# A change to a kernel

A Trainium2 kernel in raw Bass for eight cores. Each change is traced through the code before it is run; then its result is given, and at the end why.

## The inputs

From the reference program:

~~~python
D_MODEL = 1024
BATCH = 1
SEQ = 1024
DEPTH = 1
HEAD_DIM = 64
N_Q_HEADS = 8
N_KV_HEADS = 2
Q_PER_KV = N_Q_HEADS // N_KV_HEADS
ATTN_WIDTH = N_Q_HEADS * HEAD_DIM
KV_WIDTH = N_KV_HEADS * HEAD_DIM
WINDOW = 128
BLOCK = 128
N_BUCKETS = 32
MAX_DISTANCE = 128
CONV_WIDTH = D_MODEL - ATTN_WIDTH
CONV_GROUPS = 8
CONV_K = 3
IN_PROJ_WIDTH = ATTN_WIDTH + 2 * KV_WIDTH + 3 * CONV_WIDTH
D_FF = -(-8 * D_MODEL // (3 * 256)) * 256
N_MOD = 6
EPS = 1e-6
NEG_INF = -1e30
kernel_name = "hymba_swa_sink_shortconv_adaln_block"
_drawn_inputs = setup_inputs
def setup_inputs(seed: int = 0) -> dict:
    key = jax.random.key(seed)
    ks = jax.random.split(key, 20)
    f32 = jnp.float32
    n = lambda k, shape, scale: (jax.random.normal(k, shape, f32) * scale)
    return {
        "x": n(ks[0], (BATCH, SEQ, D_MODEL), 1.0),
        "c": n(ks[1], (BATCH, D_MODEL), 1.0),
        "rel_bias": n(ks[2], (N_BUCKETS, N_Q_HEADS), 0.5),
        "w_ada": n(ks[3], (DEPTH, D_MODEL, N_MOD * D_MODEL), D_MODEL ** -0.5),
        "b_ada": n(ks[4], (DEPTH, N_MOD * D_MODEL), 0.01),
        "g_norm1": 1.0 + n(ks[5], (DEPTH, D_MODEL), 0.02),
        "w_in": n(ks[6], (DEPTH, D_MODEL, IN_PROJ_WIDTH), D_MODEL ** -0.5),
        "sinks": n(ks[7], (DEPTH, N_Q_HEADS), 1.0),
        "conv_w": n(ks[8], (DEPTH, CONV_K, CONV_WIDTH), CONV_K ** -0.5),
        "g_attn_out": 1.0 + n(ks[9], (DEPTH, ATTN_WIDTH), 0.02),
        "g_conv_out": 1.0 + n(ks[10], (DEPTH, CONV_WIDTH), 0.02),
        "w_out": n(ks[11], (DEPTH, D_MODEL, D_MODEL), D_MODEL ** -0.5),
        "g_norm2": 1.0 + n(ks[12], (DEPTH, D_MODEL), 0.02),
        "w_gu": n(ks[13], (DEPTH, D_MODEL, 2 * D_FF), D_MODEL ** -0.5),
        "w_down": n(ks[14], (DEPTH, D_FF, D_MODEL), D_FF ** -0.5),
        "g_final": 1.0 + n(ks[15], (D_MODEL,), 0.02),
    }
def setup_inputs(seed=0):
    import zlib
    import numpy as np
    out = dict(_drawn_inputs(seed))
    spreads = {}
    factors = {'b_ada': 3.245,
     'g_norm1': 3.761,
     'sinks': 29.827,
     'g_attn_out': 69.672,
     'g_conv_out': 68.246,
     'g_norm2': 14.32,
     'g_final': 21.585}
    for name, (base, spread) in spreads.items():
        noise = np.random.default_rng([zlib.crc32(name.encode()), seed]).standard_normal(out[name].shape)
        drawn = base * np.exp(spread * noise) if base else spread * noise
        out[name] = __import__('jax').numpy.asarray(drawn.astype(out[name].dtype))
    for name, factor in factors.items():
        out[name] = (out[name] * factor).astype(out[name].dtype)
    return out
~~~

## The kernel

This version passes the check below. Parts that the changes do not touch are left out, as marked.

~~~python
from contextlib import ExitStack
import concourse.bass as bass
from concourse import mybir
CORES = 8
P = 128
SEQ = 1024
D = 1024
HEAD = 64
HQ = 8
HKV = 2
G = HQ // HKV
ATTN = HQ * HEAD
KVW = HKV * HEAD
CONV = D - ATTN
# ... lines 15 to 21 left out
MASKED = -1e30
KC = D // P
HALF = 512
CC = CONV // P
AC = ATTN // P
# ... lines 27 to 32 stand in the diff
V_GATTN = 3 * KC
V_GCONV = V_GATTN + AC
V_TAPS = V_GCONV + CC
V_BIAS = V_TAPS + TAPS * CC
V_SINK = V_BIAS + 4 * KC
V_SHIFT_BIAS, V_SCALE_BIAS = V_BIAS, V_BIAS + 2 * KC
V_THERE = V_SINK + HQ
V_COLS = V_THERE + 2
SLOTS = 6
SLOT = KC * HALF
GATE_AFTER = (5, 8)
# ... lines 44 to 52 stand in the diff
N_CHUNKS = len(ORDER)
AT = {chunk: n for n, chunk in enumerate(ORDER)}
C_KV, C_Q = AT["kv",], AT["q",]
C_CONV = [AT["conv", n] for n in range(3)]
C_WO = [AT["wo", half] for half in range(2)]
WD_CHUNKS = [(half, first, (2,) * ((min(KC, FC - first)) // 2)) for half in range(2) for first in range(0, FC, KC)]
WD_CHUNKS[-1] = (*WD_CHUNKS[-1][:2], (2, 2, 1, 1))
PARTS = [1] * N_CHUNKS
for _chunk, _parts in (*((("mod", i), MOD_BLOCKS) for i in range(2 * PAIRS)),
                       (("gu", 0), 4), (("gu", 1), 2), (("gu", FG - 2), 2), (("gu", FG - 1), 2)):
    PARTS[AT[_chunk]] = _parts
for _n, (_, _, _tiles) in enumerate(WD_CHUNKS):
    PARTS[AT["wd", _n]] = len(_tiles)
PT = 2
PG = KC // PT
PLAIN = 2
PIECES = [(AT["gu", n], q * PARTS[AT["gu", n]] // PG, PT * q, PT) for n in range(FG) for q in range(PG)]
DOWN_FIRST = len(PIECES)
DOWN_PIECES = []
# ... lines 72 to 81 left out
X2_SUMS = 6
# ... lines 83 to 88 left out
def hymba_block(nc, xs, cols, rowvecs, bias_tables, w_mod, w_gate, w_kv, w_q,
                w_conv, w_out, w_gu, w_down, out):
    ctx = ExitStack()
    with ctx:
        def sb(name, shape, dt=F32, stack=ctx):
            return stack.enter_context(nc.sbuf_tensor(name, shape, dt))
# ... lines 95 to 97 left out
        x2 = sb("x2", [P, 2, D])
# ... lines 99 to 101 left out
        row = sb("row", [P, 3, D])
        col = sb("col", [P, V_COLS])
        ident = sb("ident", [P, P])
        ones = sb("ones", [P, P])
        condz = sb("condz", [P, KC, 32])
        mod = sb("mod", [P, 2, 2, KC])
        sumsq = sb("sumsq", [P, 9])
        mean4 = sb("mean4", [P, 3])
        inv = sb("inv", [P, 6])
# ... lines 111 to 119 left out
        x1 = sb("x1", [P, D])
# ... lines 121 to 123 left out
        with ExitStack() as fa:
            xT = sb("xT", [P, KC, TOK], F32, fa)
            hT = sb("hT", [P, KC, TOK], F32, fa)
            bias = sb("bias", [P, HQ, TOK], F32, fa)
            with ExitStack() as fx:
                xn = sb("xn", [P, 2, D], F32, fx)
            s = sb("s", [P, HKV, G, TOK], F32, fa)
            pT = sb("pT", [P, HKV, 2, G, P], F32, fa)
            qT = sb("qT", [P, AC, P], F32, fa)
            kz = sb("kz", [P, HKV, TOK], F32, fa)
            vtok = sb("vtok", [P, 2, KVW], F32, fa)
            gate_c = sb("gate_c", [P, 2, TC], F32, fa)
            u = sb("u", [P, 2, TC], F32, fa)
            y = sb("y", [P, 2, P], F32, fa)
            conv = sb("conv", [P, CC, P], F32, fa)
# ... lines 139 to 144 stand in the diff
            act = sb("act", [P, 2, FC, P], F32R, fb)
            act_last = sb("act_last", [P, PLAIN, P], F32, fb)
            hid = sb("hid", [P, 2, 2 * P], F32, fb)
        x2g = x1n
        def flat(ap):
            return ap.rearrange("p a b -> p (a b)")
        stage = ring[:, SLOTS - 1, :]
# ... lines 152 to 173 stand in the diff
        loaded = [[sem(f"loaded{b}_{part}") for part in range(4)] for b in range(SLOTS)]
        def slot(n):
            return ring[:, n % SLOTS, :]
        def mod_block(i, b):
            return slot(AT["mod", i])[:, b * D:(b + 1) * D]
# ... lines 179 to 183 left out
        def _(sp):
            def load(n, src, width, part=0, at=0):
                sp.dma_start(slot(n)[:, at:at + width], src).then_inc(loaded[n % SLOTS][part], 16)
            def block_of(src, at, width, tiles):
                return bass.AP(tensor=src.tensor, offset=src.offset + at * P * width, ap=[[tiles * width, P], [1, tiles * width]])
# ... lines 189 to 195 stand in the diff
                    kind, *which = ORDER[m]
                    if kind == "kv":
                        sp.wait_ge(S["kv_done"], 1)
                    elif kind == "q":
                        sp.wait_ge(S["q_done"], 1)
                    elif kind == "conv":
                        sp.wait_ge(S["conv_done"], (4 * which[0] + 3) // 3 + 1)
                    elif kind == "wo":
                        sp.wait_ge(S["out_done"], which[0] + 1)
                    elif kind == "mod":
# ... lines 206 to 220 stand in the diff
                elif kind == "wd":
                    half, first, tiles = WD_CHUNKS[which[0]]
                    at = 0
                    for part, w in enumerate(tiles):
                        load(n, block_of(w_down, half * FC + first + at, HALF, w), w * HALF, part, at * HALF)
                        at += w
                    continue
                elif kind in ("kv", "q"):
                    src = {"kv": w_kv, "q": w_q}[kind]
                else:
                    src = {"mod": w_mod, "conv": w_conv, "wo": w_out, "gu": w_gu}[kind][which[0]]
                width = src.shape[1] // PARTS[n]
                for part in range(PARTS[n]):
                    load(n, block_of(src, part, width, 1), width, part, part * width)
            for half in range(2):
                sp.wait_ge(S[("y_made", "y_made_v")[half]], 1)
                sp.dma_start(out[:, half * HALF:(half + 1) * HALF], x2g[:, half * HALF:(half + 1) * HALF]).then_inc(S["stored"], 16)
            sp.wait_ge(S["stored"], 32)
        @block.gpsimd
        def _(pool):
            pool.memset(ones[:], 1.0)
            pool.memset(ident[:], 0.0)
            pool.memset(mean4[:, 0:1], 4 * EPS)
            pool.drain()
            pool.affine_select(out=ident[:], in_=ident[:], compare_op=ALU.not_equal, fill=1.0, base=0,
# ... lines 246 to 252 stand in the diff
                pool.affine_select(out=bias[:, :, 0:P], in_=bias[:, :, 0:P], compare_op=ALU.is_ge, fill=MASKED, base=1 - P,
                                   pattern=[[0, HQ], [1, P]], channel_multiplier=1).then_inc(S["bias_masked"], 1)
            mask_bias()
            c_ = X2_PARTS[0]
            pool.wait_ge(S["x2_scaled"], 1)
            pool.tensor_tensor(x2g[:, c_], x2g[:, c_], x1[:, c_], ALU.add).then_inc(S["x2_begun"], 1)
            pool.wait_ge(S["x2_squared"], 1)
            pool.tensor_tensor(x2g[:, c_], x2g[:, c_], row[:, 2, c_], ALU.mult).then_inc(S["x2_gained"], 1)
        @block.scalar
        def _(a):
# ... lines 263 to 275 stand in the diff
                             accum_out=sumsq[:, t:t + 1]).then_inc(S["x_summed"], 1)
            a.drain()
            a.wait_ge(S["const_made"], 1)
            for t in range(2):
# ... lines 280 to 285 stand in the diff
                             ACT.Copy).then_inc(S["xT_copied"], 1)
# ... lines 287 to 300 stand in the diff
                r = slice(kv * HEAD, (kv + 1) * HEAD)
                a.activation(kz[r, kv, :], ps[r, B_KV, 0:TOK], ACT.Copy)
            a.activation(vtok[:].rearrange("p t n -> p (t n)"), ps[:, B_KV, TOK:2 * TOK], ACT.Copy).then_inc(S["kv_copied"], 1)
            a.wait_ge(S["q_done"], 1)
            a.activation(qT[:].rearrange("p j n -> p (j n)"), ps[:, B_Q, :], ACT.Copy).then_inc(S["q_copied"], 1)
            def exps(kv):
                a.wait_ge(S["max_ready"], kv + 1)
                for g in range(G):
                    a.activation(s[:, kv, g, :], s[:, kv, g, :], ACT.Exp, bias=negmax[:, kv, g:g + 1],
                                 accum_out=psums[:, kv, g:g + 1])
                a.activation(esink[:, kv, :], sinkarg[:, kv, :], ACT.Exp).then_inc(S["probs_ready"], 1)
            def normalise(kv):
                a.wait_ge(S["den_ready"], kv + 1)
                for g in range(G):
                    ins = a.activation(s[:, kv, g, :], s[:, kv, g, :], ACT.Copy, scale=rden[:, kv, g:g + 1])
                ins.then_inc(S["probs_normed"], 1)
            def copy_c(i):
                a.wait_ge(S["conv_done"], i + 1)
                if i >= 2:
                    a.wait_ge(S["conv_made"], i - 1)
                a.activation(gate_c[:, i % 2, :], ps[:, B_CONV[i % 2], 0:TC], ACT.Copy).then_inc(S["c_copied"], 1)
            def copy_pT(kv):
                a.wait_ge(S["probs_turned"], kv + 1)
                b = B_PROBS[kv]
                a.activation(pT[:, kv].rearrange("p c g q -> p (c g q)"), ps[:, b:b + 2, :].rearrange("p c n -> p (c n)"),
                             ACT.Copy).then_inc(S["pT_copied"], 1)
# ... lines 327 to 333 stand in the diff
            normalise(0)
            normalise(1)
            copy_c(0)
            copy_c(1)
            square_conv(0)
            copy_pT(0)
            copy_pT(1)
            square_conv(1)
# ... lines 342 to 358 stand in the diff
                a.wait_ge(S["x1_made"], half + 1)
                a.activation(x1T[:, 4 * half:4 * half + 4, :].rearrange("p k n -> p (k n)"), x1[:, half * HALF:(half + 1) * HALF], ACT.Square,
# ... lines 361 to 367 stand in the diff
                a.activation(x1n[:, c_], x1[:, c_], ACT.Copy, scale=inv[:, 2:3]).then_inc(S["x1_scaled"], 1)
            for half in range(2):
                a.wait_ge(S["x1_turned"], half + 1)
                a.activation(flat(x1T[:, 4 * half:4 * half + 4, :]), ps[:, B_X1T + half, :], ACT.Copy).then_inc(S["x1T_copied"], 1)
            a.drain()
            def high_h2(g):
                a.wait_ge(S["mod_made"], PAIRS + g + 1)
                for k in (2 * g, 2 * g + 1):
                    ins = a.activation(h2[:, 0, k, :], x1T[:, k, :], ACT.Identity, scale=mod[:, 1, 1, k:k + 1], bias=mod[:, 1, 0, k:k + 1])
                ins.then_inc(S["h2_hi"], 1)
            def high(p):
                chunk, part, first, tiles = PIECES[p]
# ... lines 380 to 382 left out
                a.activation(whi[:, p % HIGHS, 0:tiles, :].rearrange("p k n -> p (k n)"),
                             slot(chunk)[:, first * HALF:(first + tiles) * HALF], ACT.Copy).then_inc(S["w_hi"], 1)
            def silu(n):
                a.wait_ge(S["piece_done"], PG * (n + 1))
                if n >= 2:
                    a.wait_ge(S["hid_turned"], n - 1)
                a.activation(hid[:, n % 2, :], ps[:, B_GU[n % 2], 0:2 * P], ACT.Silu).then_inc(S["silu_done"], 1)
            def act_high(n):
# ... lines 391 to 402 stand in the diff
                    if n >= 1:
                        high(PG * n + q)
                if n >= 1:
                    silu(n - 1)
                if n >= 2:
                    act_high(n - 2)
                if n - 2 in GATE_AFTER:
                    half = GATE_AFTER.index(n - 2)
                    make_gate(1, half, B_G2[half])
# ... lines 412 to 418 left out
            a.activation(act_last[:].rearrange("p k n -> p (k n)"), ps[:, B_HID[(FG - 1) % 2], 0:2 * P], ACT.Copy).then_inc(S["act_copied"], 1)
            act_high(FG - 1)
            def square_x2(n):
# ... lines 422 to 425 left out
                c_ = X2_PARTS[n]
                a.activation(flat(ps[:, B_GU[0]:B_GU[1] + 1, :])[:, c_], x2g[:, c_], ACT.Square,
                             accum_out=sumsq[:, X2_SUMS + n:X2_SUMS + n + 1]).then_inc(S["x2_squared"], 1)
            for p in range(DOWN_FIRST + 4, len(PIECES)):
                high(p)
            a.activation(root[:, 5:6], mean4[:, 0:1], ACT.Sqrt)
            square_x2(0)
            square_x2(1)
# ... lines 434 to 440 stand in the diff
        @block.vector
        def _(v):
            def inv_sqrt(n, dst, src, width, part, done=None):
                m4, g, w = (nwt[:, i:i + 1] for i in range(3))
                v.tensor_scalar(m4, src, -4.0 / width, part, ALU.mult, ALU.subtract)
                v.wait_ge(S["rooted"], n + 1)
                v.reciprocal(g, root[:, n:n + 1])
                v.drain()
                v.scalar_tensor_tensor(w, g, m4, g, ALU.mult, ALU.mult)
                v.drain()
                ins = v.scalar_tensor_tensor(dst, w, 3.0, g, ALU.add, ALU.mult)
                if done is not None:
                    ins.then_inc(done, 1)
# ... lines 454 to 462 stand in the diff
                v.tensor_scalar(xn[:, t, :], x2[:, t, :], inv[:, t:t + 1], None, ALU.mult).then_inc(S["x_scaled"], 1)
            def take_row(j):
                sub, half = divmod(j, 2)
# ... lines 466 to 468 left out
                v.tensor_tensor(arow[:, j % 2, :], ps[:, B_MULT[j], :], row[:, sub, half * HALF:(half + 1) * HALF], ALU.add).then_inc(S["gate_row"], 1)
            def dot(i, b):
                wait_loaded(v, AT["mod", i], b)
                w = mod_block(i, b)
                v.scalar_tensor_tensor(w, w, 1.0, condb[:], ALU.mult, ALU.mult, accum_out=raw[:, i, b:b + 1]).then_inc(S["mod_dotted"], 1)
            def finish_pair(sub, pair):
                i = sub * PAIRS + pair
                v.drain()
# ... lines 477 to 481 left out
                v.tensor_tensor(mod[:, sub, 0, 2 * pair:2 * pair + 2], raw[:, i, 1::2], col[:, b:b + 2], ALU.add).then_inc(S["mod_made"], 1)
            def make_pair(sub, pair, first=0):
                for b in range(first, MOD_BLOCKS):
                    dot(sub * PAIRS + pair, b)
                finish_pair(sub, pair)
            v.wait_ge(S["cols_loaded"], 16)
            v.tensor_scalar(col[:, V_SCALE_BIAS:V_SCALE_BIAS + 2 * KC], col[:, V_SCALE_BIAS:V_SCALE_BIAS + 2 * KC], 1.0, None, ALU.add)
            v.wait_ge(S["condb_made"], 1)
# ... lines 490 to 492 left out
            v.wait_ge(S["bias_masked"], 1)
            v.tensor_scalar(bias[:, :, P:TOK], bias[:, :, P:TOK], col[:, V_THERE + 1:V_THERE + 2], None, ALU.add)
            v.drain()
            def softmax(kv):
                heads = slice(kv * G, (kv + 1) * G)
                b = B_SCORES[kv]
                v.wait_ge(S["scores_done"], kv + 1)
                v.scalar_tensor_tensor(s[:, kv], ps[:, b:b + 2, :].rearrange("p b (g k) -> p (b g) k", g=2), HEAD ** -0.5,
                                       bias[:, heads, ::-1], ALU.mult, ALU.add).then_inc(S["scores_read"], 1)
                v.drain()
                v.tensor_reduce(top[:, kv, :], s[:, kv], AX.X, ALU.max)
                v.drain()
                v.scalar_tensor_tensor(negmax[:, kv, :], top[:, kv, :], -1.0, nsink[:, heads], ALU.mult, ALU.min)
                v.drain()
                v.tensor_tensor(sinkarg[:, kv, :], negmax[:, kv, :], col[:, V_SINK + kv * G:V_SINK + (kv + 1) * G],
                                ALU.add).then_inc(S["max_ready"], 1)
            def denominators(kv):
                v.wait_ge(S["probs_ready"], kv + 1)
                v.tensor_tensor(rden[:, kv, :], psums[:, kv, :], esink[:, kv, :], ALU.add)
                v.drain()
                v.reciprocal(rden[:, kv, :], rden[:, kv, :]).then_inc(S["den_ready"], 1)
            def gated_conv(i):
                bank, uu, yy = ps[:, B_CONV[i % 2], :], u[:, i % 2, :], y[:, i % 2, :]
                v.wait_ge(S["c_copied"], i + 1)
                v.tensor_tensor(uu, bank[:, TC:2 * TC], gate_c[:, i % 2, :], ALU.mult)
                v.drain()
                v.tensor_scalar(uu[:, 0:HALO], uu[:, 0:HALO], col[:, V_THERE:V_THERE + 1], None, ALU.mult)
                v.drain()
                tap = V_TAPS + i
                v.tensor_scalar(yy, uu[:, 0:P], col[:, tap:tap + 1], None, ALU.mult)
                for j in range(1, TAPS):
                    v.drain()
                    v.scalar_tensor_tensor(yy, uu[:, j:j + P], col[:, tap + j * CC:tap + j * CC + 1], yy, ALU.mult, ALU.add)
                v.drain()
                v.tensor_tensor(conv[:, i, :], bank[:, 2 * TC:2 * TC + P], yy, ALU.mult).then_inc(S["conv_made"], 1)
            softmax(0)
            softmax(1)
            denominators(0)
            denominators(1)
            gated_conv(0)
# ... lines 533 to 563 stand in the diff
                v.wait_ge(S["x1T_copied"], g // 2 + 1)
                for k in (2 * g, 2 * g + 1):
                    v.tensor_scalar(h2_full[:, k, :], x1T[:, k, :], mod[:, 1, 1, k:k + 1], mod[:, 1, 0, k:k + 1], ALU.mult, ALU.add)
                v.drain()
            def low_h2(g):
                v.wait_ge(S["h2_hi"], g + 1)
                k = slice(2 * g, 2 * g + 2)
                v.tensor_tensor(h2[:, 1, k, :], h2_full[:, k, :], h2[:, 0, k, :], ALU.subtract).then_inc(S["h2_lo"], 1)
            def low(p):
                chunk, part, first, tiles = PIECES[p]
                v.wait_ge(S["w_hi"], p + 1)
                if p >= LOWS:
                    v.wait_ge(S["piece_done"], p - LOWS + 1)
# ... lines 577 to 587 stand in the diff
            full_h2(3)
            low_h2(3)
            def hidden(n):
                v.wait_ge(S["silu_done"], n + 1)
                v.tensor_tensor(hid[:, n % 2, :], ps[:, B_GU[n % 2], 2 * P:4 * P], hid[:, n % 2, :], ALU.mult).then_inc(S["hid_made"], 1)
            def act_low(n):
                v.wait_ge(S["act_hi"], n + 1)
                v.tensor_tensor(act[:, 1, 2 * n:2 * n + 2, :].rearrange("p k n -> p (k n)"), ps[:, B_HID[n % 2], 0:2 * P],
                                act[:, 0, 2 * n:2 * n + 2, :].rearrange("p k n -> p (k n)"), ALU.subtract).then_inc(S["act_lo"], 1)
# ... lines 597 to 611 left out
            def scale_x2(n):
                c_ = X2_PARTS[n]
# ... lines 614 to 619 left out
            def add_x1(n):
                c_ = X2_PARTS[n]
                v.tensor_tensor(x2g[:, c_], x2g[:, c_], x1[:, c_], ALU.add).then_inc(S["x2_made"], 1)
# ... lines 623 to 627 left out
            v.drain()
            add_x1(1)
            add_x1(2)
            v.wait_ge(S["x2_squared"], 1)
            v.tensor_scalar(mean4[:, 2:3], sumsq[:, X2_SUMS:X2_SUMS + 1], 4.0 / D, 4 * EPS, ALU.mult, ALU.add)
            v.drain()
            v.wait_ge(S["x2_squared"], 2)
# ... lines 635 to 641 stand in the diff
            pe.wait_ge(S["const_made"], 1)
            pe.wait_ge(S["c_loaded"], 16)
# ... lines 644 to 651 stand in the diff
                wait_loaded(pe, chunk)
                for k in range(KC):
                    g = k % 4
                    ins = pe.matmul(ps[32 * g:32 * g + 32, B_MULT[j], :], condz[:, k, :], w[:, k, :], start=k < 4, stop=k >= 4)
                ins.then_inc(S["gate_multiplied"], 1)
            def sum_gate(j, bank):
                pe.wait_ge(S["gate_row"], j + 1)
                pe.matmul(ps[:, bank, :], ones[:], arow[:, j % 2, :], start=True, stop=True).then_inc(S["gate_summed"], 1)
            for t in range(2):
                pe.wait_ge(S["x_scaled"], t + 1)
# ... lines 662 to 672 stand in the diff
            wait_loaded(pe, C_KV)
            for k in range(KC):
                pe.wait_ge(S["h_made"], k + 1)
                ends = dict(stop=k == KC - 1, skip_group_check=True)
                pe.matmul(ps[:, B_KV, 0:TOK], kv[:, 0, k, :], hT[:, k, :], start=k == 0, **ends)
                for t in range(2):
                    ins = pe.matmul(ps[:, B_KV, TOK + t * KVW:TOK + (t + 1) * KVW], hT[:, k, t * P:(t + 1) * P], kv[:, 1, k, :], start=False, **ends)
                if k == 0:
                    wait_loaded(pe, C_Q)
                if k == KC - 1:
                    ins.then_inc(S["kv_done"], 1)
                for j in range(AC):
                    ins = pe.matmul(ps[:, B_Q, j * P:(j + 1) * P], wq[:, j, k, :], hT[:, k, P:TOK], start=k == 0 and j == 0, **ends)
            ins.then_inc(S["q_done"], 1)
            def conv_tile(i):
                if i >= 2:
                    pe.wait_ge(S["conv_made"], i - 1)
                for m in range(3):
                    tile = 3 * i + m
                    chunk = C_CONV[tile // 4]
                    wait_loaded(pe, chunk)
                    w = slot(chunk).rearrange("p (t k n) -> p t k n", t=4, k=KC)
                    width = P if m == 2 else TC
                    for k in range(KC):
                        ins = pe.matmul(ps[:, B_CONV[i % 2], m * TC:m * TC + width], w[:, tile % 4, k, :], hT[:, k, TOK - width:TOK],
                                        start=k == 0, stop=k == KC - 1)
                ins.then_inc(S["conv_done"], 1)
            def turn_probs(kv_):
                pe.wait_ge(S["probs_normed"], kv_ + 1)
                for c_ in range(2):
                    for g in range(G):
                        ins = pe.transpose(ps[:, B_PROBS[kv_] + c_, g * P:(g + 1) * P], s[:, kv_, g, c_ * P:(c_ + 1) * P], ident[:])
                ins.then_inc(S["probs_turned"], 1)
            def pv(kv_):
                pe.wait_ge(S["pT_copied"], kv_ + 1)
                for c_ in range(2):
                    ins = pe.matmul(ps[kv_ * HEAD:(kv_ + 1) * HEAD, B_ATTN, :], vtok[:, c_, kv_ * HEAD:(kv_ + 1) * HEAD],
                                    pT[:, kv_, c_].rearrange("p g q -> p (g q)"), start=c_ == 0, stop=c_ == 1)
                ins.then_inc(S["pv_done"], 1)
# ... lines 712 to 719 stand in the diff
                ins.then_inc(S["scores_done"], 1)
            conv_tile(0)
            conv_tile(1)
            turn_probs(0)
            pe.wait_ge(S["scores_read"], 2)
            turn_probs(1)
# ... lines 726 to 758 stand in the diff
                ins = pe.transpose(ps[:, B_X1T + k // 4, (k % 4) * P:(k % 4 + 1) * P], x1n[:, k * P:(k + 1) * P], ident[:])
                if k % 4 == 3:
                    ins.then_inc(S["x1_turned"], 1)
            def high_products(p, bank, lhs, first_tile, tiles, start):
                pe.wait_ge(S["w_hi"], p + 1)
                for q in range(tiles):
                    for m in range(2):
                        pe.matmul(ps[:, bank, :], lhs[:, m, first_tile + q, :], whi[:, p % HIGHS, q, :], start=start and q == 0 and m == 0, stop=False)
            def low_products(p, bank, lhs, first_tile, tiles, stop):
                pe.wait_ge(S["w_lo"], p + 1)
                for q in range(tiles):
                    ins = pe.matmul(ps[:, bank, :], lhs[:, 0, first_tile + q, :], wlo[:, p % LOWS, q, :], start=False, stop=stop and q == tiles - 1)
# ... lines 771 to 778 left out
            for n in range(FG):
                if n >= 2:
                    pe.wait_ge(S["hid_made"], n - 1)
                for q in range(PG + 1):
                    if n == 0 and q < PG:
                        pe.wait_ge(S["h2_lo"], q + 1)
# ... lines 785 to 795 left out
            def low_down(n):
                half, first, tiles = DOWN_PIECES[n]
                low_products(DOWN_FIRST + n, B_DOWN[half], act, first, tiles, half == 0 and first + tiles == FC)
            for n, (half, first, tiles) in enumerate(DOWN_PIECES):
                if n == 1:
                    turn_hidden(FG - 1)
                if half == 0:
                    pe.wait_ge(S["act_lo"], (first + tiles) // 2)
# ... lines 804 to 808 left out
            for q in range(PLAIN):
                wait_loaded(pe, N_CHUNKS - 1, PARTS[N_CHUNKS - 1] - PLAIN + q)
                at = (FC - PLAIN - WD_CHUNKS[-1][1] + q) * HALF
# ... lines 812 to 824 left out
def kernel(x, c, rel_bias, w_ada, b_ada, g_norm1, w_in, sinks, conv_w, g_attn_out, g_conv_out, w_out,
# ... lines 826 to 853 left out
    for half, first, widths in WD_CHUNKS:
# ... lines 855 to 857 left out
    cols = np.concatenate(
# ... lines 859 to 876 left out
    for core in range(CORES):
        there = core > 0
        own = {
            "xs": np.ascontiguousarray(blocks[core:core + 2].transpose(1, 0, 2)),
            "cols": np.concatenate([cols, np.tile(np.array([[float(there), 0.0 if there else MASKED]], np.float32), (P, 1))], axis=1),
# ... lines 882 to 891 left out
~~~

## The check

Each version is built for the chip and then run in the instruction-level simulator with its race detector on. The run must end, and the outputs must be finite and agree with the reference within bounds. A version can fail by a data race, a semaphore race, a deadlock, NaN or inf, wrong values, a read of memory that it has not written, or a refusal by the build. The simulator fills memory that was never written with NaN and refuses most reads of bytes that still belong to an earlier tile.

## Change 1, to the kernel above

~~~diff
--- before.py
+++ after.py
@@ -27,6 +27,9 @@
 FC = FF // P
 FG = FF // (2 * P)
 DIAGS = 2 * P
+SHIFTS = 8
+WINDOW_ROWS = P // 2 + SHIFTS
+WINDOWS = DIAGS // SHIFTS - WINDOW_ROWS // SHIFTS + 1
 TOK = 2 * P
 TC = P + HALO
 V_COND, V_GN1, V_GN2 = 0, KC, 2 * KC
@@ -44,9 +47,9 @@
 GATES = [(2, 0), (2, 1), (5, 0), (5, 1)]
 PAIRS = KC // 2
 MOD_BLOCKS = 4
-ORDER = [("mod", 0), ("kv",), ("q",), ("mod", 1), ("mod", 2), ("mod", 3)]
-ORDER += [("conv", 0), ("conv", 1), ("conv", 2), ("gate", 0), ("gate", 1), ("wo", 0), ("wo", 1)]
-ORDER += [("mod", PAIRS + pair) for pair in range(PAIRS)]
+ORDER = [("mod", 0), ("mod", 1), ("mod", 2), ("kv",), ("q",), ("mod", 3)]
+ORDER += [("conv", 0), ("conv", 1), ("conv", 2), ("mod", PAIRS), ("gate", 0), ("gate", 1), ("wo", 0), ("wo", 1)]
+ORDER += [("mod", PAIRS + pair) for pair in range(1, PAIRS)]
 for _g in range(FG):
     ORDER += [("gu", _g)] + [("gate", 2 + half) for half in range(2) if GATE_AFTER[half] == _g]
 ORDER += [("wd", n) for n in range(6)]
@@ -139,6 +142,7 @@
             sq = sb("sq", [P, KC, P], F32, fa)
             mT = sb("mT", [P, KC, P], F32, fa)
             x1T = sb("x1T", [P, KC, P], F32, fa)
+            norm = sb("norm", [P, 2, 4, P], F32, fa)
         with ExitStack() as fb:
             whi = sb("whi", [P, HIGHS, PT, HALF], F32R, fb)
             wlo = sb("wlo", [P, LOWS, PT, HALF], F32R, fb)
@@ -152,22 +156,21 @@
         tables = stage[0:BUCKETS, 0:HQ + DIAGS]
         rtab = tables[:, 0:HQ]
         onehot = tables[:, HQ:HQ + DIAGS]
-        diag = flat(mT[0:HQ])[:, 0:DIAGS]
-        diag_dram = nc.dram_tensor("diag_dram", (HQ, DIAGS), F32, kind="Internal").ap()
+        windows = flat(mT[0:WINDOW_ROWS])[:, 0:WINDOWS * HQ]
         ps = ctx.enter_context(nc.psum_tensor("ps", [P, 8, HALF], F32))
         B_KV, B_Q, B_SCORES, B_CONV = 0, 1, (2, 4), (6, 7)
-        B_PROBS, B_ATTN, B_RMS, B_G1, B_WO_ATTN, B_WO_CONV, B_X1T = (0, 2), 4, (5, 5), (0, 1), (2, 3), (6, 7), 2
-        B_GAIN, B_DIAG, B_GU, B_HID, B_DOWN, B_G2 = 6, 7, (0, 1), (2, 3), (4, 5), (6, 7)
-        B_COND, B_MULT = 4, (0, 1, 6, 7)
+        B_PROBS, B_ATTN, B_RMS, B_G1, B_WO, B_X1T = (0, 2), 4, (5, 6), (0, 1), (2, 3), 4
+        B_GAIN, B_WINDOWS, B_GU, B_HID, B_DOWN, B_G2 = 4, 7, (0, 1), (2, 3), (4, 5), (6, 7)
+        B_COND, B_MULT, B_BIAS = 4, (0, 1, 6, 7), 6
         names = """cols_loaded rows_loaded table_loaded x_loaded
             c_loaded cond_spread condb_made
-            const_made kz_cleared row_cleared condz_cleared cond_made gain_spread gain_copied diag_summed diag_made diag_stored bias_loaded bias_masked
+            const_made kz_cleared row_cleared condz_cleared cond_made gain_spread gain_copied windows_made windows_copied bias_spread bias_copied bias_masked
             x_summed rooted mean_made x_scaled x_turned xT_copied
             gate_multiplied gate_row gate_summed mod_dotted mod_made gate_made h_made
             kv_done kv_copied q_done q_copied scores_done scores_read max_ready probs_ready den_ready probs_normed
-            probs_turned pT_copied pv_done attn_squared attn_summed conv_done
+            probs_turned pT_copied pv_done attn_squared attn_summed conv_done group_rooted
             c_copied conv_made conv_squared conv_summed m_attn_made m_conv_made
-            out_done out_attn_done group_copied x1_made x1_inv x1_squared x1_scaled x1_turned x1T_copied h2_hi h2_lo
+            out_done x1_made x1_inv x1_squared x1_scaled x1_turned x1T_copied h2_hi h2_lo
             w_hi w_lo piece_done silu_done hid_made hid_turned act_hi act_lo act_copied
             down_done x2_scaled x2_begun x2_made x2_squared x2_gained y_inv y_made y_made_v stored""".split()
         S = {n: sem(n) for n in names}
@@ -189,7 +192,7 @@
             def wait_slot(n):
                 m = n - SLOTS
                 if m == -1:
-                    sp.wait_ge(S["diag_made"], 1)
+                    sp.wait_ge(S["windows_made"], 1)
                 elif m >= 0 and ORDER[m][0] in ("gu", "wd"):
                     sp.wait_ge(S["w_lo"], sum(piece[0] <= m for piece in PIECES))
                 elif m >= 0:
@@ -206,15 +209,9 @@
                         sp.wait_ge(S["mod_dotted"], MOD_BLOCKS * (which[0] + 1))
                     else:
                         sp.wait_ge(S["gate_multiplied"], which[0] + 1)
+            sp.dma_start(col[:], cols).then_inc(S["cols_loaded"], 16)
             sp.dma_start(x2[:], xs).then_inc(S["x_loaded"], 16)
             for n, (kind, *which) in enumerate(ORDER):
-                if n == AT["mod", 1]:
-                    sp.wait_ge(S["diag_made"], 1)
-                    sp.dma_start(diag_dram, diag).then_inc(S["diag_stored"], 16)
-                elif n == C_CONV[0]:
-                    sp.wait_ge(S["diag_stored"], 16)
-                    sp.dma_start(bias[:, :, 0:P], bass.AP(tensor=diag_dram.tensor, offset=0,
-                                                          ap=[[1, P], [DIAGS, HQ], [1, P]])).then_inc(S["bias_loaded"], 16)
                 wait_slot(n)
                 if kind == "gate":
                     src = w_gate[which[0]]
@@ -246,7 +243,7 @@
                                pattern=[[-1, P]], channel_multiplier=1).then_inc(S["const_made"], 1)
             pool.memset(kz[:], 0.0).then_inc(S["kz_cleared"], 1)
             def mask_bias():
-                pool.wait_ge(S["bias_loaded"], 16)
+                pool.wait_ge(S["bias_copied"], 1)
                 pool.affine_select(out=bias[:, :, P:TOK], in_=bias[:, :, 0:P], compare_op=ALU.is_gt, fill=MASKED, base=P - 1,
                                    pattern=[[0, HQ], [-1, P]], channel_multiplier=-1)
                 pool.drain()
@@ -263,13 +260,9 @@
             def take_root(n, src, width, part):
                 a.activation(root[:, n:n + 1], src, ACT.Sqrt, scale=4.0 / width, bias=part).then_inc(S["rooted"], 1)
             a.dma_start(condb[0:1, :], rowvecs[:, 3 * D:4 * D]).then_inc(S["c_loaded"], 16)
-            a.dma_start(col[:], cols).then_inc(S["cols_loaded"], 16)
             a.dma_start(tables, bias_tables).then_inc(S["table_loaded"], 16)
             a.wait_ge(S["row_cleared"], 1)
             a.dma_start(flat(row[0:1]), rowvecs[:, 0:3 * D]).then_inc(S["rows_loaded"], 16)
-            a.wait_ge(S["cols_loaded"], 16)
-            a.wait_ge(S["condz_cleared"], 1)
-            a.activation(condz[:, :, 0], col[:, V_COND:V_COND + KC], ACT.Silu).then_inc(S["cond_made"], 1)
             a.wait_ge(S["x_loaded"], 16)
             for t in range(2):
                 a.activation(xT[:, 4 * t:4 * t + 4, :].rearrange("p k n -> p (k n)"), x2[:, t, :], ACT.Square,
@@ -280,6 +273,9 @@
                 take_root(t, sumsq[:, t:t + 1], D, mean4[:, 0:1])
             a.wait_ge(S["cond_spread"], 1)
             a.activation(condb[:], flat(ps[:, B_COND:B_COND + 2, :]), ACT.Silu).then_inc(S["condb_made"], 1)
+            a.wait_ge(S["cols_loaded"], 16)
+            a.wait_ge(S["condz_cleared"], 1)
+            a.activation(condz[:, :, 0], col[:, V_COND:V_COND + KC], ACT.Silu).then_inc(S["cond_made"], 1)
             for t in range(2):
                 a.wait_ge(S["x_turned"], t + 1)
                 a.activation(xT[:, :, t * P:(t + 1) * P], ps[:, 2 * t:2 * t + 2, :].rearrange("p b (k n) -> p (b k) n", n=P),
@@ -287,14 +283,22 @@
             def make_gate(sub, half, bank):
                 a.wait_ge(S["gate_summed"], 2 * sub + half + 1)
                 a.activation(row[:, sub, half * HALF:(half + 1) * HALF], ps[:, bank, :], ACT.Copy).then_inc(S["gate_made"], 1)
+            a.wait_ge(S["windows_made"], 1)
+            a.activation(windows, ps[0:WINDOW_ROWS, B_WINDOWS, 0:WINDOWS * HQ], ACT.Copy).then_inc(S["windows_copied"], 1)
             a.wait_ge(S["gain_spread"], 1)
             a.activation(row[:, 2, :], flat(ps[:, B_GAIN:B_GAIN + 2, :]), ACT.Copy).then_inc(S["gain_copied"], 1)
             a.drain()
-            for pair in range(PAIRS):
+            def make_h(pair):
                 a.wait_ge(S["mod_made"], pair + 1)
                 for k in (2 * pair, 2 * pair + 1):
                     a.activation(hT[:, k, :], xT[:, k, :], ACT.Identity, scale=mod[:, 0, 1, k:k + 1],
                                  bias=mod[:, 0, 0, k:k + 1]).then_inc(S["h_made"], 1)
+            make_h(0)
+            a.wait_ge(S["bias_spread"], 1)
+            a.activation(bias[:, :, 0:P].rearrange("p h (b s) -> p h b s", s=SHIFTS),
+                         flat(ps[:, B_BIAS:B_BIAS + 2, :]).rearrange("p (s b h) -> p h b s", s=SHIFTS, h=HQ), ACT.Copy).then_inc(S["bias_copied"], 1)
+            for pair in range(1, PAIRS):
+                make_h(pair)
             a.wait_ge(S["kz_cleared"], 1)
             a.wait_ge(S["kv_done"], 1)
             for kv in range(HKV):
@@ -327,7 +331,6 @@
             def square_conv(i):
                 a.wait_ge(S["conv_made"], i + 1)
                 a.activation(sq[:, AC + i, :], conv[:, i, :], ACT.Square).then_inc(S["conv_squared"], 1)
-                a.activation(mT[:, AC + i, :], conv[:, i, :], ACT.Copy, scale=col[:, V_GCONV + i:V_GCONV + i + 1]).then_inc(S["m_conv_made"], 1)
             exps(0)
             exps(1)
             a.drain()
@@ -342,17 +345,12 @@
             copy_c(2)
             a.wait_ge(S["pv_done"], 2)
             a.activation(sq[:, 0:AC, :].rearrange("p j n -> p (j n)"), ps[:, B_ATTN, :], ACT.Square).then_inc(S["attn_squared"], 1)
-            for j in range(AC):
-                ins = a.activation(mT[:, j, :], ps[:, B_ATTN, j * P:(j + 1) * P], ACT.Copy, scale=col[:, V_GATTN + j:V_GATTN + j + 1])
-            ins.then_inc(S["m_attn_made"], 1)
             square_conv(2)
             copy_c(3)
             square_conv(3)
             for n, summed in enumerate(("attn_summed", "conv_summed")):
                 a.wait_ge(S[summed], 1)
-                a.activation(sumsq[:, 4 + n:5 + n], ps[:, B_RMS[n], 0:1], ACT.Copy).then_inc(S["group_copied"], 1)
-                a.drain()
-                take_root(2 + n, sumsq[:, 4 + n:5 + n], (ATTN, CONV)[n], mean4[:, 0:1])
+                a.activation(norm[:, n, 0, :], ps[:, B_RMS[n], 0:P], ACT.Sqrt, scale=4.0 / (ATTN, CONV)[n], bias=mean4[:, 0:1]).then_inc(S["group_rooted"], 1)
             make_gate(0, 0, B_G1[0])
             make_gate(0, 1, B_G1[1])
             for half in range(2):
@@ -361,7 +359,7 @@
                              accum_out=sumsq[:, 2 + half:3 + half]).then_inc(S["x1_squared"], 1)
             a.drain()
             a.wait_ge(S["mean_made"], 1)
-            take_root(4, sumsq[:, 3:4], D, mean4[:, 1:2])
+            take_root(2, sumsq[:, 3:4], D, mean4[:, 1:2])
             a.wait_ge(S["x1_inv"], 1)
             for half in range(2):
                 c_ = slice(half * HALF, (half + 1) * HALF)
@@ -391,12 +389,12 @@
                 a.wait_ge(S["hid_turned"], n + 1)
                 a.activation(act[:, 0, 2 * n:2 * n + 2, :].rearrange("p k n -> p (k n)"), ps[:, B_HID[n % 2], 0:2 * P], ACT.Copy).then_inc(S["act_hi"], 1)
             high_h2(0)
+            high_h2(1)
+            high_h2(2)
             high(0)
-            high_h2(1)
+            high_h2(3)
             high(1)
-            high_h2(2)
             high(2)
-            high_h2(3)
             high(3)
             for n in range(FG):
                 for q in range(PG):
@@ -434,7 +432,7 @@
             square_x2(2)
             a.drain()
             a.wait_ge(S["mean_made"], 2)
-            take_root(5, sumsq[:, X2_SUMS + 2:X2_SUMS + 3], D, mean4[:, 2:3])
+            take_root(3, sumsq[:, X2_SUMS + 2:X2_SUMS + 3], D, mean4[:, 2:3])
             a.wait_ge(S["x2_gained"], 1)
             a.wait_ge(S["y_inv"], 1)
             a.activation(x2g[:, 0:HALF], x2g[:, 0:HALF], ACT.Copy, scale=inv[:, 3:4]).then_inc(S["y_made"], 1)
@@ -454,9 +452,6 @@
                 v.drain()
             v.memset(row[:, 0:2, :], 0.0).then_inc(S["row_cleared"], 1)
             v.memset(condz[:], 0.0).then_inc(S["condz_cleared"], 1)
-            v.wait_ge(S["table_loaded"], 16)
-            v.wait_ge(S["diag_summed"], 1)
-            v.tensor_copy(diag, ps[0:HQ, B_DIAG, 0:DIAGS]).then_inc(S["diag_made"], 1)
             for t in range(2):
                 v.wait_ge(S["x_summed"], t + 1)
                 inv_sqrt(t, inv[:, t:t + 1], sumsq[:, t:t + 1], D, mean4[:, 0:1])
@@ -533,31 +528,49 @@
             gated_conv(1)
             gated_conv(2)
             gated_conv(3)
+            def group_norm(n, summed, width):
+                root_, m4, g, w = (norm[:, n, i, :] for i in range(4))
+                v.wait_ge(S[summed], 1)
+                v.tensor_scalar(m4, ps[:, B_RMS[n], 0:P], -4.0 / width, mean4[:, 0:1], ALU.mult, ALU.subtract)
+                v.wait_ge(S["group_rooted"], n + 1)
+                v.reciprocal(g, root_)
+                v.drain()
+                v.tensor_tensor(w, g, g, ALU.mult)
+                v.drain()
+                v.tensor_tensor(w, w, m4, ALU.mult)
+                v.drain()
+                v.scalar_tensor_tensor(w, w, 3.0, g, ALU.add, ALU.mult)
+                v.drain()
+                return w
+            def merge_attn():
+                w = group_norm(0, "attn_summed", ATTN)
+                for j in range(AC):
+                    ins = v.scalar_tensor_tensor(mT[:, j, :], ps[:, B_ATTN, j * P:(j + 1) * P], col[:, V_GATTN + j:V_GATTN + j + 1], w, ALU.mult, ALU.mult)
+                ins.then_inc(S["m_attn_made"], 1)
+            def merge_conv():
+                w = group_norm(1, "conv_summed", CONV)
+                for i in range(CC):
+                    ins = v.scalar_tensor_tensor(mT[:, AC + i, :], conv[:, i, :], col[:, V_GCONV + i:V_GCONV + i + 1], w, ALU.mult, ALU.mult)
+                ins.then_inc(S["m_conv_made"], 1)
+            merge_attn()
             v.wait_ge(S["rows_loaded"], 16)
             take_row(0)
             take_row(1)
-            v.wait_ge(S["group_copied"], 1)
-            inv_sqrt(2, inv[:, 4:5], sumsq[:, 4:5], ATTN, mean4[:, 0:1])
-            v.wait_ge(S["group_copied"], 2)
-            inv_sqrt(3, inv[:, 5:6], sumsq[:, 5:6], CONV, mean4[:, 0:1])
+            merge_conv()
             make_pair(1, 0)
             for half in range(2):
                 c_ = slice(half * HALF, (half + 1) * HALF)
                 v.wait_ge(S["gate_made"], half + 1)
-                v.wait_ge(S["out_attn_done"], half + 1)
-                v.scalar_tensor_tensor(x1[:, c_], ps[:, B_WO_ATTN[half], :], inv[:, 4:5], row[:, 0, c_], ALU.mult, ALU.mult)
-                v.drain()
-                v.tensor_tensor(x1[:, c_], x1[:, c_], x2[:, 1, c_], ALU.add)
                 v.wait_ge(S["out_done"], half + 1)
-                v.scalar_tensor_tensor(row[:, 0, c_], ps[:, B_WO_CONV[half], :], inv[:, 5:6], row[:, 0, c_], ALU.mult, ALU.mult)
-                v.drain()
-                v.tensor_tensor(x1[:, c_], x1[:, c_], row[:, 0, c_], ALU.add).then_inc(S["x1_made"], 1)
+                v.tensor_tensor(x1[:, c_], ps[:, B_WO[half], :], row[:, 0, c_], ALU.mult)
+                v.drain()
+                v.tensor_tensor(x1[:, c_], x1[:, c_], x2[:, 1, c_], ALU.add).then_inc(S["x1_made"], 1)
             v.wait_ge(S["x1_squared"], 1)
             v.tensor_scalar(mean4[:, 1:2], sumsq[:, 2:3], 4.0 / D, 4 * EPS, ALU.mult, ALU.add).then_inc(S["mean_made"], 1)
             dot(PAIRS + 1, 0)
             v.drain()
             v.wait_ge(S["x1_squared"], 2)
-            inv_sqrt(4, inv[:, 2:3], sumsq[:, 3:4], D, mean4[:, 1:2], S["x1_inv"])
+            inv_sqrt(2, inv[:, 2:3], sumsq[:, 3:4], D, mean4[:, 1:2], S["x1_inv"])
             make_pair(1, 1, 1)
             def full_h2(g):
                 v.drain()
@@ -577,11 +590,11 @@
                 v.tensor_tensor(wlo[:, p % LOWS, 0:tiles, :].rearrange("p k n -> p (k n)"),
                                 slot(chunk)[:, first * HALF:(first + tiles) * HALF],
                                 whi[:, p % HIGHS, 0:tiles, :].rearrange("p k n -> p (k n)"), ALU.subtract).then_inc(S["w_lo"], 1)
-            make_pair(1, 2)
             full_h2(0)
             low_h2(0)
             full_h2(1)
             low_h2(1)
+            make_pair(1, 2)
             full_h2(2)
             low_h2(2)
             make_pair(1, 3)
@@ -635,7 +648,7 @@
             v.scalar_tensor_tensor(mean4[:, 2:3], sumsq[:, X2_SUMS + 1:X2_SUMS + 2], 4.0 / D, mean4[:, 2:3], ALU.mult, ALU.add).then_inc(S["mean_made"], 1)
             v.drain()
             v.wait_ge(S["x2_squared"], 3)
-            inv_sqrt(5, inv[:, 3:4], sumsq[:, X2_SUMS + 2:X2_SUMS + 3], D, mean4[:, 2:3], S["y_inv"])
+            inv_sqrt(3, inv[:, 3:4], sumsq[:, X2_SUMS + 2:X2_SUMS + 3], D, mean4[:, 2:3], S["y_inv"])
             v.scalar_tensor_tensor(x2g[:, HALF:D], x2g[:, HALF:D], inv[:, 3:4], row[:, 2, HALF:D], ALU.mult, ALU.mult).then_inc(S["y_made_v"], 1)
         @block.tensor
         def _(pe):
@@ -644,8 +657,6 @@
             for b in range(2):
                 ins = pe.matmul(ps[:, B_COND + b, :], ones[0:1, :], condb[0:1, b * HALF:(b + 1) * HALF], start=True, stop=True)
             ins.then_inc(S["cond_spread"], 1)
-            pe.wait_ge(S["table_loaded"], 16)
-            pe.matmul(ps[0:HQ, B_DIAG, 0:DIAGS], rtab, onehot, start=True, stop=True).then_inc(S["diag_summed"], 1)
             def multiply_gate(j):
                 chunk = AT["gate", j]
                 w = slot(chunk).rearrange("p (k n) -> p k n", k=KC)
@@ -662,11 +673,23 @@
                 for k in range(KC):
                     ins = pe.transpose(ps[:, 2 * t + k // 4, (k % 4) * P:(k % 4 + 1) * P], xn[:, t, k * P:(k + 1) * P], ident[:])
                 ins.then_inc(S["x_turned"], 1)
+            pe.wait_ge(S["table_loaded"], 16)
+            for b in range(WINDOWS):
+                ins = pe.matmul(ps[0:WINDOW_ROWS, B_WINDOWS, b * HQ:(b + 1) * HQ], onehot[:, b * SHIFTS:b * SHIFTS + WINDOW_ROWS], rtab, start=True, stop=True)
+            ins.then_inc(S["windows_made"], 1)
             pe.wait_ge(S["rows_loaded"], 16)
-            pe.wait_ge(S["diag_made"], 1)
+            pe.wait_ge(S["condb_made"], 1)
             for b in range(2):
                 ins = pe.matmul(ps[:, B_GAIN + b, :], ones[0:1, :], row[0:1, 2, b * HALF:(b + 1) * HALF], start=True, stop=True)
             ins.then_inc(S["gain_spread"], 1)
+            pe.wait_ge(S["windows_copied"], 1)
+            width = P // SHIFTS * HQ
+            for t in range(2):
+                at = t * (P // 2) // SHIFTS * HQ
+                for s_ in range(SHIFTS):
+                    ins = pe.matmul(ps[t * (P // 2):(t + 1) * (P // 2), B_BIAS + s_ * width // HALF, s_ * width % HALF:s_ * width % HALF + width],
+                                    ident[0:WINDOW_ROWS, s_:s_ + P // 2], windows[:, at:at + width], start=True, stop=True)
+            ins.then_inc(S["bias_spread"], 1)
             kv = slot(C_KV).rearrange("p (t k n) -> p t k n", t=4, k=KC)
             wq = slot(C_Q).rearrange("p (t k n) -> p t k n", t=AC, k=KC)
             pe.wait_ge(S["xT_copied"], 2)
@@ -712,8 +735,8 @@
             pe.wait_ge(S["kv_copied"], 1)
             pe.wait_ge(S["q_copied"], 1)
             pe.wait_ge(S["cond_made"], 1)
-            pe.wait_ge(S["condb_made"], 1)
             pe.wait_ge(S["gain_copied"], 1)
+            pe.wait_ge(S["bias_copied"], 1)
             for kv_ in range(HKV):
                 for g in range(G):
                     ins = pe.matmul(ps[:, B_SCORES[kv_] + g // 2, (g % 2) * TOK:(g % 2 + 1) * TOK], qT[:, g, :], kz[:, kv_, :], start=True, stop=True)
@@ -726,33 +749,29 @@
             conv_tile(2)
             pv(0)
             pv(1)
+            conv_tile(3)
             pe.wait_ge(S["attn_squared"], 1)
             for j in range(AC):
-                ins = pe.matmul(ps[:, B_RMS[0], 0:1], sq[:, j, :], ones[:, 0:1], start=j == 0, stop=j == AC - 1)
+                ins = pe.matmul(ps[:, B_RMS[0], 0:P], ones[:], sq[:, j, :], start=j == 0, stop=j == AC - 1)
             ins.then_inc(S["attn_summed"], 1)
-            conv_tile(3)
-            def project(half, bank, first, last, done):
+            multiply_gate(0)
+            multiply_gate(1)
+            pe.wait_ge(S["conv_squared"], CC)
+            for i in range(CC):
+                ins = pe.matmul(ps[:, B_RMS[1], 0:P], ones[:], sq[:, AC + i, :], start=i == 0, stop=i == CC - 1)
+            ins.then_inc(S["conv_summed"], 1)
+            sum_gate(0, B_G1[0])
+            sum_gate(1, B_G1[1])
+            for half in range(2):
                 wait_loaded(pe, C_WO[half])
                 w = slot(C_WO[half]).rearrange("p (k n) -> p k n", k=KC)
-                for m in range(first, last):
-                    ins = pe.matmul(ps[:, bank[half], :], mT[:, m, :], w[:, m, :], start=m == first, stop=m == last - 1)
-                ins.then_inc(S[done], 1)
-            multiply_gate(0)
-            multiply_gate(1)
-            pe.wait_ge(S["m_attn_made"], 1)
-            sum_gate(0, B_G1[0])
-            sum_gate(1, B_G1[1])
-            project(0, B_WO_ATTN, 0, AC, "out_attn_done")
-            pe.wait_ge(S["conv_squared"], CC)
-            pe.wait_ge(S["group_copied"], 1)
-            for i in range(CC):
-                ins = pe.matmul(ps[:, B_RMS[1], 0:1], sq[:, AC + i, :], ones[:, 0:1], start=i == 0, stop=i == CC - 1)
-            ins.then_inc(S["conv_summed"], 1)
-            pe.wait_ge(S["m_conv_made"], CC)
-            project(0, B_WO_CONV, AC, KC, "out_done")
-            pe.wait_ge(S["group_copied"], 2)
-            project(1, B_WO_ATTN, 0, AC, "out_attn_done")
-            project(1, B_WO_CONV, AC, KC, "out_done")
+                for m in range(KC):
+                    if m == 0:
+                        pe.wait_ge(S["m_attn_made"], 1)
+                    elif m == AC:
+                        pe.wait_ge(S["m_conv_made"], 1)
+                    ins = pe.matmul(ps[:, B_WO[half], :], mT[:, m, :], w[:, m, :], start=m == 0, stop=m == KC - 1)
+                ins.then_inc(S["out_done"], 1)
             for k in range(KC):
                 if k % 4 == 0:
                     pe.wait_ge(S["x1_scaled"], k // 4 + 1)
~~~

### Trace

1. Hunks in order.
- Constants: SHIFTS=8, WINDOW_ROWS=72, WINDOWS=32-9+1=24.
- ORDER: now 0-5 mod0, mod1, mod2, kv, q, mod3; 6-8 conv; 9 mod4; 10-11 gates; 12-13 wo; 14-16 mod5-7; 17 gu0.
- SBUF: `norm` adds 4 KiB per partition; `windows` takes over `diag`'s place in mT.
- Banks: B_RMS (5,6), B_WO (2,3), B_X1T 4, B_GAIN 4, B_WINDOWS 7, B_BIAS 6.
- Semaphores: diag and group_copied names go; windows, bias and group_rooted names arrive.
- SP: cols moves here; the DRAM bounce goes; slot 5 waits `windows_made`.
- Pool waits `bias_copied`.
- ACT: windows and bias copies, `make_h`, row-wide roots, high_h2 order, root indices 2 and 3.
- DVE: `group_norm`, `merge_attn`, `merge_conv`, shorter x1, make_pair(1,2) moved.
- PE: window and shift matmuls, ones-weighted sums, merged projection.

2. Is the new bias arithmetic right? `onehot[:, b * SHIFTS:b * SHIFTS + WINDOW_ROWS]` gives windows[r, 8b+h] = diag[h][8b+r]. At b=0 it takes columns 0:72, at b=12 96:168, at b=23 184:256, the end of DIAGS. The 24*8=192 output columns fit bank 7.
The shift for t, s yields out[i, 8b+h] = diag[h][64t+8b+i+s]. With q=64t+i and j=8b+s this is diag[q+j], as the removed DRAM pattern gave. For s=0,3,7 the columns start at 0, 384 and 896, so s=7 lands in bank 7 columns 384:512. For t=1 the columns of windows are 64:192. The ident slice is at most 7:71. The rearrangement "p (s b h) -> p h b s" matches these columns. Output partitions 64:128 start on a legal column tile.

3. Are windows and the tables ordered? PE waits `table_loaded`. ACT waits `windows_made`, copies, and increments `windows_copied`; PE waits that before reading mT and rewriting bank 7. SP's n=5 load over the tables waits `windows_made`, which follows the last PE read. The later mT writes follow `attn_summed`, which PE issues after the shift matmuls and after waiting `bias_copied`. These bytes are ordered.

4. Banks early on. Gain now shares banks 4-5 with cond; `pe.wait_ge(S["condb_made"], 1)` precedes it. Scores wait `gain_copied` and `bias_copied`, which also clears 6-7 before conv_tile(0). WO in 2-3 follows pv, which waited for both pT copies. RMS[1] in bank 6 follows `conv_squared` >= 4, hence all four conv reads. X1T in 4-5 follows x1, hence the merges.

5. Could the ring deadlock? Loads n=6,7,8 wait mod_dotted 4, 8, 12; n=9 kv_done; n=10 q_done; n=11 mod_dotted 16; n=12,13,14 conv_done 2, 3, 4; n=15 mod_dotted 20; n=16,17 gate_multiplied 1, 2; n=18,19 out_done 1, 2. The dots for mod0-3 precede `softmax`, in lines partly left out. Mod4 needs only kv_done, and make_pair(1,0) consumes it after merge_conv. Every producer comes earlier than the load that waits on it.

6. The three-way chain around the norms. PE runs conv_tile(3) before the attention sum and needs conv_made 2. ACT reaches copy_c(3) after conv_made 3, and DVE finishes gated_conv(3). ACT then waits attn_summed and conv_summed; PE's conv sum needs only conv_squared and the gates. DVE takes group_rooted 1, then rows, and PE's sum_gate waits those rows. merge_conv gets group_rooted 2 with no dependence on make_gate. The chain ends.

7. The h2 order. ACT's high_h2(2) needs mod_made 7. DVE reaches make_pair(1,2) after low_h2(1), which needs only h2_hi 2. high_h2(3) needs make_pair(1,3), after low_h2(2) and h2_hi 3. ACT's `high(0)` between them needs gu0, which SP issues after gate_multiplied 2. No cycle appears.

8. Norm mathematics. root = sqrt(4ms+4eps) and m4 = -(4ms+4eps); w = (g*g*m4+3)*g is about 2g, the inverse rms. `ones[:]` as stationary operand spreads each token's sum over all partitions, matching mT's feature-by-token layout. Drains separate the dependent DVE operations. Each scalar_tensor_tensor has one PSUM input. Roots 2 and 3 wait rooted 3 and 4, consistent after dropping two scalar roots.

9. Who reads the sums' banks, and when? ACT: `a.wait_ge(S[summed], 1)`, then the Sqrt from `ps[:, B_RMS[n], 0:P]`. DVE: `v.wait_ge(S[summed], 1)`, then `v.tensor_scalar(m4, ps[:, B_RMS[n], 0:P], ...)`. Both touch bank 5, partitions 0-127, for n=0. Is there an order between them? `v.wait_ge(S["group_rooted"], n + 1)` comes after the DVE read, so it orders only the reciprocal. ACT waits nothing from DVE before its Sqrt. At n=0 both can be blocked on attn_summed=1 and released by the same PE matmul.

10. Is that only a harmless pair of reads? The Trainium skill's PSUM page says two engines on one bank and quadrant at once raise a collision, ScalarE read with VectorE read included, and colliding readers mostly get wrong data. For n=1 the same pair falls on bank 6. There DVE may arrive late after take_row(1), but no semaphore forces that. The removed code had ACT alone read the RMS bank, copy it to sumsq, and DVE read SBUF. Elsewhere in the printed code, silu then hidden, act_high then act_low, and copy_c then gated_conv each put DVE behind ACT's increment. The new pair has no such line.

11. Could another wait close it indirectly? ACT's preceding instruction is square_conv(3), which waits conv_made 4; DVE's preceding work is gated_conv(3), which produces that value. This orders neither RMS read against the other. For bank 5 the sum may already be finished, so ACT reads after square_conv(3) while DVE reads directly after gated_conv(3); overlap depends on timing alone. The suspicion follows through to an unordered bank conflict.

12. Space. `norm` lies at the end of fa, so no earlier fa address shifts, and fb reuses the same base. Its bytes are last read in merge_conv, before any fb write could reach them through m_conv_made and out_done. HIGHS, LOWS and several buffers are in lines left out, so the total cannot be formed and a refusal cannot be shown.

13. Weighing: values, slot waits and bytes hold together. The one open fault is the ACT and DVE read of bank 5, then bank 6, with no order between them. Whether the detector reports a pair of reads is the main uncertainty. The expected first failure is a PSUM bank conflict between the Sqrt and the m4 tensor_scalar.

Verdict before the run: it fails with a data race (chance of passing: 38 in 100).

### Result

The version failed with a data race.

~~~text
RaceCondition: Single-core race (core 0)
READ(mean4) without proper synchronization with prior op WRITE(mean4) which is Pool instruction #7, but this READ is only synchronized with Pool instructions through #4.
Prior Instruction I-177 :  PL Memset out=[dt.float32@mean4_set:[[3, 128], [1, 1]]] mode=Const constant=914765757 
Current Instruction I-591 : DVE TensorScalarPtr wait:S[x_summed]>=1 out=[dt.float32@nwt_set:[[3, 128], [1, 1]]] in=[dt.float32@sumsq_set:[[9, 128], [1, 1]], -0.00390625, dt.float32@mean4_set:[[3, 128], [1, 1]]] op0=AluOpType.mult reverse0=False op1=AluOpType.subtract reverse1=False apply_transpose=False is_tensor_scalar_addr=False is_scalar_tensor_tensor=False is_tensor_tensor_scan=False negate_second_output=False 
~~~

## Trying a fix

The message pairs two accesses of `mean4`. Pool #7, I-177, is the memset whose constant 914765757 is the bit pattern of 4e-6, so it is `pool.memset(mean4[:, 0:1], 4 * EPS)`. I-591 is the DVE `tensor_scalar` in `inv_sqrt(0, ...)`, with -4/1024 and `x_summed` >= 1; its order reaches only Pool #4. ACT increments `x_summed` before its own wait for `const_made`, so that count says nothing of the memset. The removed `v.wait_ge(S["diag_summed"], 1)` ordered it: PE waits `const_made` before the deleted diagonal matmul. Waiting in `inv_sqrt` for `rooted` comes after this read. DVE needs `const_made` itself, incremented after Pool's drain. One wait before the loop serves both tokens and every later DVE read of `mean4[:, 0:1]`, including those in `group_norm`. PE and ACT already wait for `const_made`; no second printed place needs it.

~~~diff
--- before.py
+++ after.py
@@ -453,4 +453,5 @@
             v.memset(row[:, 0:2, :], 0.0).then_inc(S["row_cleared"], 1)
             v.memset(condz[:], 0.0).then_inc(S["condz_cleared"], 1)
+            v.wait_ge(S["const_made"], 1)
             for t in range(2):
                 v.wait_ge(S["x_summed"], t + 1)
~~~

The wait puts the drained memset before both `inv_sqrt` reads. Its count is 1 and Pool reaches that increment without waiting for another engine, so no cycle is added, and no space is used. The restored order may uncover a later fault: the unordered ACT and DVE reads of banks 5 and 6 remain, and the space total rests on left-out lines. The other printed orders traced to the removed diagonal waits are replaced explicitly, so passing is likely. Chance of passing: 80 in 100.

The patched version failed with a data race.

~~~text
PsumBankConflict: PSUM bank conflict (core 0): Activation READ(ps) and the earlier DVE READ(ps) both use PSUM bank 5, partitions 0-31, and nothing orders them: the earlier instruction is DVE instruction #80 and engine Activation is only synchronized with DVE instructions through #79. Two engines may not access one 2048-byte PSUM bank within the same 32-partition quadrant at the same time, reads included and whether or not their bytes overlap (here partitions 0-127 on DVE and 0-127 on Activation): the bank is one single-ported RAM per partition and the hardware does not arbitrate. On trn2 the NEFF runs to completion and NRT reports TRAINIUM_NC_ERROR_TYPE_PSUM_COLLISION (NRT_EXEC_COMPLETED_WITH_ERR, code 1004), a colliding read can return corrupted data and a colliding Activation or DVE write is mostly dropped; measured for every pairing of a PE write, an Activation read or write and a DVE read or write in one block, clean across quadrants and across banks. Order the two with a semaphore wait, or put them on different banks. (neuron-cc's scheduler fences such pairs, in a pass concourse
~~~

### A second try, on top of the first

The `mean4` race is gone, and the fault that it hid now shows: steps 9 and 10 of the trace found it. The message, cut after "in a pass concourse", names two reads of `ps` in bank 5, partitions 0-31. DVE #80 is `group_norm(0, ...)` computing `m4`; the Activation read is the `ACT.Sqrt` into `norm[:, 0, 0, :]`. Activation is ordered only through DVE #79, likely the last product of `gated_conv(3)`. Both readers wait for `attn_summed`, and DVE waits for `group_rooted` only after its read. The repair can put one read behind the other. `group_rooted` already counts the finished Sqrt, so waiting for it before `m4` needs no new semaphore, and the shared helper mends bank 6 for `conv_summed` too.

~~~diff
--- before.py
+++ after.py
@@ -533,6 +533,6 @@
                 root_, m4, g, w = (norm[:, n, i, :] for i in range(4))
                 v.wait_ge(S[summed], 1)
+                v.wait_ge(S["group_rooted"], n + 1)
                 v.tensor_scalar(m4, ps[:, B_RMS[n], 0:P], -4.0 / width, mean4[:, 0:1], ALU.mult, ALU.subtract)
-                v.wait_ge(S["group_rooted"], n + 1)
                 v.reciprocal(g, root_)
                 v.drain()
~~~

DVE now reads bank 5 after Sqrt 1 and bank 6 after Sqrt 2. Neither Sqrt waits for `m4`, and the conv sum needs no row from DVE, so the earlier wait closes no cycle. Counts and space stay the same. Later users of banks 4 to 6 follow `m_attn_made` or `m_conv_made` through the projection. A further hidden conflict or wrong values in left-out lines remain possible, but the printed orders favour passing. Chance of passing: 84 in 100.

The patched version passed the check.

The run confirms both waits together: `const_made` before the first `mean4` read, and `group_rooted` before the `m4` read of banks 5 and 6. The patched version was not run on a chip. It cures both faults. In the first try "both tokens" is wrong: the loop's `t` counts two blocks of 128 tokens. Given up is the chance for the `m4` computation to overlap the Sqrt, which the bank rule forbids. The bank 6 half was never reported by a run and was not tested alone. No other printed place needs mending.

## Why change 1 failed

A read on one engine of what another wrote needs a wait that follows the write; the code and the first message give that rule. Before the change, `diag_summed` protected the DVE read of the scalar at second hand, through PE.

The second run showed a second fault. Two engines may not use one PSUM bank in one quadrant at the same time, so something must order their accesses, and this holds for two reads as well. That rule comes from its message and from the Trainium skill's PSUM page. Before the change, ACT alone read the RMS banks and DVE read the copy in `sumsq`.

On a chip nothing orders the two either. The Trainium skill's overview calls unsynced access from parallel engines a real hazard, so a late memset would leave a stale scalar in m4. How often the timing allows that was not run.

The trace in hindsight. The verdict, a data race, was right, but the first failure was another: steps 9 to 11 chose the RMS bank reads, while the first message names `mean4`. The second run bears those steps out for bank 5, so the detector does report a pair of reads, which step 13 left uncertain. No step listed the waits lost with the diag block. Step 13, "The one open fault is the ACT and DVE read", is false: the `mean4` read was open as well. Its "values, slot waits and bytes hold together" is false for the same read. Step 9, "ACT waits nothing from DVE before its Sqrt", is false: `square_conv(3)` waits `conv_made` 4, as step 11 says. Step 8, "Each scalar_tensor_tensor has one PSUM input", is false: those in `merge_conv` and the one in `group_norm` have none. Step 5 rested partly on left-out lines.

To carry over. When a change deletes a wait, list every write that the wait also ordered through another engine's earlier waits, and check that each later access that relied on that order still has one. When it lets a second engine access a PSUM bank in the same quadrant, order the accesses of the two engines, reads included.
